# A change to a kernel

A Trainium2 kernel in raw Bass. Each change is traced through the code before it is run; then its result is given, and at the end why.

## The inputs

From the reference program:

~~~python
D_MODEL = 1024
BATCH = 1
SEQ = 1024
DEPTH = 1
A_HEADS = 4
A_HEAD_DIM = 64
A_WIDTH = A_HEADS * A_HEAD_DIM
A_DECAY_LORA = 64
A_ICL_LORA = 64
A_GATE_LORA = 128
A_LN_EPS = 64e-5
B_HEADS = 4
B_HEAD_DIM = 64
B_WIDTH = B_HEADS * B_HEAD_DIM
B_CONV = 4
B_CHUNK = 128
C_Q_HEADS = 8
C_KV_HEADS = 2
C_HEAD_DIM = 64
C_WIDTH = C_Q_HEADS * C_HEAD_DIM
C_KV_WIDTH = C_KV_HEADS * C_HEAD_DIM
WINDOW = 128
C_BLOCK = 128
N_BRANCH = 3
N_GROUPS = 4
EXPERTS_PER_GROUP = 8
N_EXPERTS = N_GROUPS * EXPERTS_PER_GROUP
TOP_K = 2
D_EXPERT = 512
MOE_BLOCK = 128
EPS = 1e-6
ADA_GATE_INIT = 0.5
A_SIZES = (A_WIDTH, A_WIDTH, A_WIDTH, A_DECAY_LORA, A_ICL_LORA, A_GATE_LORA)
A_SHIFT_WIDTH = sum(A_SIZES)
REST_SIZES = (B_WIDTH, B_WIDTH, B_WIDTH, B_WIDTH, B_HEADS, B_HEADS,
              C_WIDTH, C_KV_WIDTH, C_KV_WIDTH, N_BRANCH * D_MODEL)
N_IN = A_SHIFT_WIDTH + sum(REST_SIZES)
kernel_name = 'hybrid_rwkv7_mlstm_swa_hmoe_block'
~~~

The reference program's inputs, by name, type and shape:

~~~text
x: float32 [1, 1024, 1024]
c: float32 [1, 1024]
w_ada: float32 [1, 1024, 6144]
b_ada: float32 [1, 6144]
norm1_g: float32 [1, 1024]
norm2_g: float32 [1, 1024]
w_in: float32 [1, 1024, 5896]
mu_a: float32 [1, 1024]
w0_a: float32 [1, 256]
w2_a: float32 [1, 64, 256]
a0_a: float32 [1, 256]
a2_a: float32 [1, 64, 256]
g2_a: float32 [1, 128, 256]
kk_a: float32 [1, 256]
ka_a: float32 [1, 256]
rk_a: float32 [1, 4, 64]
lnx_g_a: float32 [1, 256]
lnx_b_a: float32 [1, 256]
conv_w_b: float32 [1, 4, 512]
conv_b_b: float32 [1, 512]
bi_b: float32 [1, 4]
bf_b: float32 [1, 4]
hn_g_b: float32 [1, 4, 64]
qn_g_c: float32 [1, 64]
kn_g_c: float32 [1, 64]
sink_c: float32 [1, 8]
w_br_a: float32 [1, 256, 1024]
w_br_b: float32 [1, 256, 1024]
w_br_c: float32 [1, 512, 1024]
w_out: float32 [1, 1024, 1024]
w_rg: float32 [1, 1024, 4]
b_rg: float32 [1, 4]
w_re: float32 [1, 1024, 32]
b_re: float32 [1, 32]
w_e_in: float32 [1, 32, 1024, 1024]
w_e_out: float32 [1, 32, 512, 1024]
~~~

## The kernel

This version passes the check below. Parts that the changes do not touch are left out, as marked.

~~~python
import concourse.bass as bass
from concourse import mybir
from contextlib import ExitStack
T, D = 1024, 1024
P = 128
NT, KT = T // P, D // P
H, N = 4, 64
CH = 8
NG, NE, TOPK, DE = 4, 32, 2, 512
CAP = 96
NX = (T * TOPK - 1) // CAP
NB = NE + NX
# ... lines 13 to 15 left out
KAPPA = 0.6065306597126334
BIG = 1e30
def hybrid_block(nc, I, out, dram):
    f32, i32 = mybir.dt.float32, mybir.dt.int32
    ALU, ACT, AX = mybir.AluOpType, mybir.ActivationFunctionType, mybir.AxisListType.X
    ds, ts = bass.ds, bass.ts
    x1_d, xn_d, yslot_d, gates_d, ga_d, mp_d = dram
    ctx = ExitStack()
    with ctx:
        SB = ctx.enter_context(nc.sbuf_tensor("arena", [P, 52992], f32))[:, :]
        PS = [ctx.enter_context(nc.psum_tensor(f"bank{i}", [P, 512], f32))[:, :] for i in range(8)]
        sems = {}
        def sem(name):
            if name not in sems:
                sems[name] = ctx.enter_context(nc.semaphore(name))
            return sems[name]
        def view(off, *dims):
            n = 1
            for d in dims:
                n *= d
            v = SB[:, off:off + n]
            if len(dims) == 2:
                v = v.rearrange("p (a b) -> p a b", a=dims[0])
            if len(dims) == 3:
                v = v.rearrange("p (a b c) -> p a b c", a=dims[0], b=dims[1])
            return v
# ... lines 42 to 53 left out
        PA = view(16384, 8, T)
# ... lines 55 to 62 left out
        CS = view(TMP0, 2, 9, 129)
        KK = view(TMP0 + 2322, 2, T)
        BA = view(TMP0 + 4370, 2, T)
        TMP1 = TMP0 + 6418
        RAW = [view(TMP1, 1028), view(TMP1 + 1028, 1028)]
        at = [TMP1 + 2056]
# ... lines 69 to 76 left out
        ident, ones = small(P), small(P)
# ... lines 78 to 95 left out
        w0c, a0c, kkc, kac, rkc = (vcol(2) for _ in range(5))
# ... lines 97 to 108 left out
        acc = small(512)
# ... lines 110 to 118 left out
        def btmp(*dims):
# ... lines 120 to 124 left out
            assert b0[0] <= TMP1
# ... lines 126 to 137 left out
        assert b0[0] <= TMP0 + 5416
# ... lines 139 to 146 left out
        def atmp(*dims):
            n = 1
            for d in dims:
                n *= d
            if a0_[0] <= 32768 < a0_[0] + n:
                a0_[0] = 36864
            if 36864 < a0_[0] < TMP0 < a0_[0] + n:
                a0_[0] = 26624
            v = view(a0_[0], *dims)
            a0_[0] += n
            assert a0_[0] <= TMP0 and (a0_[0] <= 28672 or n + a0_[0] > 28672)
            return v
        a_sm = atmp(H, 4, P)
        a_lo = [atmp(H, N) for _ in range(6)]
        a_T, a_Tt = atmp(H, N), atmp(H, N)
# ... lines 162 to 167 stand in the diff
        a_sg = view(TMP1 + 256, P)
        a_wr = view(TMP1 + 384, 2, P)
        a_e = view(TMP1 + 640, 2, 129)
        a_ei = view(TMP1 + 898, 2, P)
# ... lines 172 to 181 stand in the diff
        k_rn = [view(31744, T), view(36864, T)]
        MT = [HT[:, c] for c in range(8)]
        GA = [view(TMP0 + T * c, T) for c in range(6)] + [view(26624, T), view(27648, T)]
        YT = [PA[:, 0], PA[:, 1], QK[:, 0], QK[:, 1], QC[:, 0], QC[:, 1], QC[:, 2], QC[:, 3]]
# ... lines 186 to 193 left out
        def rtmp(*dims):
# ... lines 195 to 199 left out
            assert r0_[0] <= TMP1 + 2056
# ... lines 201 to 228 left out
        def bc(ap, n):
            return ap.unsqueeze(2).to_broadcast([ap.shape[0], ap.shape[1], n])
        def mm(o, l, r, start=True, stop=True):
            return nc.tensor.matmul(o, l, r, start=start, stop=stop)
        V, A, G, E = nc.vector, nc.scalar, nc.gpsimd, nc.tensor
        TT, TS, STT = V.tensor_tensor, V.tensor_scalar, V.scalar_tensor_tensor
# ... lines 235 to 289 left out
        def _(sp):
# ... lines 291 to 324 left out
            def columns(dst, o, c):
                sp.dma_start(dst, w_in[:, :, ds(o + P * c, P)]).then_inc(sem("fill_w"), 16)
# ... lines 327 to 335 left out
            def first_gate(c):
                sp.wait_ge(sem("ga_out"), 2 * c)
                sp.dma_start(ga_d[ds(c - 1, 1)].rearrange("o p n -> (o p) n"), ga_o).then_inc(sem("part_st"), 16)
# ... lines 339 to 342 left out
            def weights_c(c):
                columns(FW, OFF_G + 2 * D, c)
                for a in range(2):
                    sp.dma_start(FWC[64 * a:64 * a + 64], w_brc[a, :, :, ds(P * c, P)]).then_inc(sem("fill_w"), 16)
            def weights_b(c):
                sp.dma_start(FWB, w_in[:, :, ds(OFF_G + D + P * c, P)]).then_inc(sem("fill_wb"), 16)
                sp.dma_start(FBB, w_brb[:, :, ds(P * c, P)]).then_inc(sem("fill_wb"), 16)
# ... lines 350 to 353 left out
            def part(c):
                sp.wait_ge(sem("m_added"), 2 * c)
                sp.dma_start(mp_d[ds(c - 1, 1)].rearrange("o p n -> (o p) n"), mp).then_inc(sem("part_st"), 16)
# ... lines 357 to 363 left out
            sp.wait_ge(sem("mix_done"), 3 * NT)
# ... lines 365 to 376 left out
            sp.wait_ge(sem("m_added"), 2 * NT + 2)
# ... lines 378 to 436 left out
        def _(pool):
            chain = [0]
            def link(ins):
                chain[0] += 1
                ins.then_inc(sem("pool_step"), 1)
                pool.wait_ge(sem("pool_step"), chain[0])
# ... lines 443 to 489 left out
            def attn(c, first=False):
                if not first:
                    pool.wait_ge(sem("c_scores"), c)
                G.tensor_copy(c_k, KC[:, ds(P * c, 2 * P)])
                G.tensor_copy(c_q, QC[:, :, ts(c, P)]).then_inc(sem("mix_staged"), 1)
            attn(0, True)
            with pool.Fori(1, NT) as c:
# ... lines 497 to 500 left out
            def mlstm(c, first=False):
# ... lines 502 to 505 left out
                G.tensor_copy(b_v[:, :, 0:64], VO[:, ds(c, 1), 0:256].rearrange("p o (h n) -> p (o h) n", h=H))\
                    .then_inc(sem("mix_staged"), 1)
                pool.wait_ge(sem("b_exp"), c + 1)
                G.tensor_tensor(b_e, b_e, U.unsqueeze(1).to_broadcast([P, H, P]), ALU.mult).then_inc(sem("b_masked"), 1)
            mlstm(0, True)
            with pool.Fori(1, NT) as c:
# ... lines 512 to 522 stand in the diff
                for q in range(6):
# ... lines 524 to 535 stand in the diff
                G.tensor_tensor(MT[c][:, hs], MT[c][:, hs], GA[c][:, hs], ALU.add).then_inc(sem("m_added"), 1)
            pool.wait_ge(sem("o_mm"), 2)
            link(G.iota(r_i4, pattern=[[1, NG]], base=0, channel_multiplier=0, allow_small_or_imprecise_dtypes=True))
            G.iota(r_io, pattern=[[1, NE]], base=0, channel_multiplier=0, allow_small_or_imprecise_dtypes=True)\
# ... lines 540 to 546 left out
            def gather(e, s, wait):
                G.tensor_copy(i_ix[s], i_tab[:, ds(e, 1)]).then_inc(sem("ix_set"), 1)
# ... lines 549 to 557 left out
            with pool.Fori(1, NE // 2) as i:
# ... lines 559 to 563 left out
            with pool.If(n_extra > 0):
                with pool.Fori(0, NX) as j:
                    with pool.If(n_extra > j):
                        pool.wait_ge(sem("extra_go"), j + 1)
                        G.tensor_copy(i_ix[2], i_tab[:, ds(NE + j, 1)]).then_inc(sem("ix_set"), 1)
# ... lines 569 to 587 left out
        def _(pe):
            pe.wait_ge(sem("setup_pool"), CONSTS)
            pe.wait_ge(sem("vecs_in"), 16 * len(vec_rows))
            E.transpose(PS[7][:, 0:NV], vrow[0:NV, :], ident[0:NV, 0:NV]).then_inc(sem("vecs_T"), 1)
# ... lines 592 to 703 left out
            def attn(c, first=False):
                pe.wait_ge(sem("mix_staged"), c + 1)
# ... lines 706 to 726 left out
                pe.wait_ge(sem("mix_y"), c + 1)
                for i in range(4):
                    ins = E.transpose(PS[0][:, ts(i, P)], c_y[:, 2 * i:2 * i + 2, :].rearrange("p a n -> p (a n)"), ident)
                ins.then_inc(sem("mix_yT"), 1)
# ... lines 731 to 733 left out
            pe.wait_ge(sem("mix_done"), NT)
# ... lines 735 to 746 left out
            def mlstm(c, first=False):
                pe.wait_ge(sem("mix_staged"), NT + c + 1)
# ... lines 749 to 766 left out
                for h in range(H):
                    a, p = h % 2, h // 2
                    ins = mm(PS[7][64 * a:64 * a + 64, ds(65 * p, 65)], b_kt[:, ts(h, N)], b_wv[:, h, :])
# ... lines 770 to 772 left out
                for h in range(H):
                    ins = mm(PS[4][:, ds(65 * h, 65)], b_sw[:, h, :], b_v[:, h, :])
                ins.then_inc(sem("b_num"), 1)
                fill(c, first, 8, 16)
                pe.wait_ge(sem("mix_y"), NT + c + 1)
                for p in range(2):
                    ins = E.transpose(PS[3][:, ts(2 + p, P)], b_hh[:, 2 * p:2 * p + 2, :].rearrange("p a n -> p (a n)"), ident)
                ins.then_inc(sem("mix_yT"), 1)
            mlstm(0, True)
            with pe.Fori(1, NT) as c:
                mlstm(c)
            pe.wait_ge(sem("mix_done"), NT + NT)
            pe.wait_ge(sem("setup_act"), A_TANH)
            q = 0
            for p in range(2):
                for half in range(2):
# ... lines 789 to 791 left out
                    mm(PS[2 * (q % 2)], w2a2[0:64, ts(p, P)], PA[0:64, 6, hs])
                    mm(PS[2 * (q % 2) + 1], w2a2[64:128, ts(p, P)], PA[64:128, 6, hs]).then_inc(sem("a_lora"), 1)
# ... lines 794 to 800 left out
            def side(c, first, j0, j1):
                for n, k, n_of in fill_sums[j0:j1]:
                    hs, third = slice(512 * (n % 2), 512 * (n % 2) + 512), n < 2
                    if k == 0:
                        if n == 0:
                            pe.wait_ge(sem("fill_w"), 16 * 2 * NT + 48 * c + 48)
                        if n == 2:
                            pe.wait_ge(sem("fill_wb"), 32 * c + 32)
                        if n or not first:
                            pe.wait_ge(sem("m_sg"), 4 * c + n)
                    if k == 8 and (n or not first):
                        pe.wait_ge(sem("m_prod"), 4 * c + n)
                    if k < 8:
                        ins = mm(PS[6], (FW if third else FWB)[:, k, :], HT[:, k, hs], k == 0, k == 7)
                    else:
                        w, y = (FWC, YT[4:8]) if third else (FBB, YT[2:4])
# ... lines 817 to 824 stand in the diff
                    E.transpose(PS[0][:, ts(p, P)], a_ar[:, p, 0, :], ident)
                    E.transpose(PS[0][:, ts(2 + p, P)], a_bk[:, p, 0, :], ident)
                    E.transpose(PS[1][:, ts(p, P)], a_bk[:, p, 1, :], ident)
                    ins = E.transpose(PS[1][:, ts(2 + p, P)], a_v[:, p, :], ident)
                ins.then_inc(sem("a_tr"), 1)
                for p in range(2):
                    for k in range(2):
                        for a, rows in enumerate(halves):
                            ins = mm(PS[2 + 2 * p + a][:, ts(k, 256)], a_bk[rows, p, k, :],
# ... lines 834 to 839 stand in the diff
                        side(c, first, 4 + 4 * q, 6 + 4 * q)
                    if q < 6:
                        pe.wait_ge(sem("a_lo"), 12 * c + 2 * q + 2)
# ... lines 843 to 845 left out
                    for h in range(H):
                        if q == 6:
                            ins = mm(PS[2][halves[1], ts(h, N)], a_sm[halves[0], h, 0, halves[1]], a_T[halves[0], h, :])
                            continue
                        for b in halves:
                            ins = mm(PS[2][b, ts(h, N)], a_lo[q][b, h, :], a_T[b, h, :] if q else id64[b])
                    ins.then_inc(sem("a_A1"), 1)
                    if q:
                        side(c, first, 6 + 4 * q, 8 + 4 * q)
# ... lines 855 to 867 left out
                        ins.then_inc(sem("a_Pt"), 1)
                pe.wait_ge(sem("a_tok"), c + 1)
                for h in range(H):
# ... lines 871 to 877 stand in the diff
                pe.wait_ge(sem("a_Zs"), c + 1)
                pe.wait_ge(sem("a_Tt"), 7 * c + 7)
                for h in range(H):
                    ins = mm(PS[2][:, ts(h, P)], a_full[:, h, :], a_AZ[:, h, :])
                ins.then_inc(sem("a_WU"), 1)
                side(c, first, 32, 34)
                pe.wait_ge(sem("a_WUs"), c + 1)
                for h in range(H):
                    a, p = h % 2, h // 2
                    rows = slice(64 * a, 64 * a + 64)
                    mm(PS[3][rows, ts(p, P)], a_WU[:, h, 0:N], a_sm[:, h, 1, :])
                    ins = mm(PS[4][rows, ts(p, N)], a_WU[:, h, 0:N], a_tok[:, 0, ts(h, N)])
                for h in range(H):
                    a, p = h % 2, h // 2
                    rows = slice(64 * a, 64 * a + 64)
                    mm(PS[5][rows, ds(256 + 64 * p, N)], a_tok[:, 1, ts(h, N)], a_tok[:, 2, ts(h, N)], True, False)
                    ins = mm(PS[5][rows, ds(256 + 64 * p, N)], a_tok[:, 0, ts(h, N)], a_WU[:, h, N:P], False, True)
# ... lines 895 to 900 stand in the diff
                    o = PS[1][:, ts(h, N)]
                    mm(o, a_sm[:, h, 3, :], a_tok[:, 2, ts(h, N)], True, False)
                    mm(o, a_sm[:, h, 1, :], a_WU[:, h, N:P], False, True)
                for h in range(H):
                    a, p = h % 2, h // 2
                    rows = slice(64 * a, 64 * a + 64)
                    mm(PS[3 + a][:, ts(p, N)], a_wr[rows, p, :], a_st[rows, p, :])
# ... lines 908 to 920 stand in the diff
                    pe.wait_ge(sem("m_prod"), 4 * NT)
                else:
                    pe.wait_ge(sem("m_prod"), 4 * NT + n - 3)
# ... lines 924 to 926 left out
            pe.wait_ge(sem("m_added"), 2 * NT + 16)
            pe.wait_ge(sem("m_prod"), 4 * NT + 16)
            pe.wait_ge(sem("merge_w"), 48)
            def router(t):
                pe.wait_ge(sem("x_norm"), NT + t + 1)
                for k in range(KT):
                    ins = E.transpose(PS[4 + k // 4][:, ts(k % 4, P)], o_n[t % 2][:, ts(k, P)], ident)
# ... lines 934 to 961 left out
            def xT(e, s):
                for k in range(KT):
                    ins = E.transpose(PS[k // 4][:, ts(k % 4, CAP)], e_xs[s][0:CAP, ts(k, P)], ident[0:CAP, 0:CAP])
# ... lines 965 to 1015 left out
            with pe.Fori(1, NE // 2) as i:
# ... lines 1017 to 1022 left out
                pe.wait_ge(sem("y_out"), 2 * (e - 1))
# ... lines 1024 to 1032 left out
                pe.wait_ge(sem("y_out"), 2 * e)
# ... lines 1034 to 1037 left out
            pe.wait_ge(sem("y_out"), 2 * (NE - 1))
            second(1)
            n_extra = pe.value_load(i_ex[0:1, NX:NX + 1], min_val=0, max_val=NX)
            with pe.If(n_extra > 0):
                with pe.Fori(0, NX) as j:
                    with pe.If(n_extra > j):
# ... lines 1044 to 1054 left out
                        pe.wait_ge(sem("y_out"), 2 * (NE + j))
# ... lines 1056 to 1061 left out
        def _(act):
            chain = [0]
            def link(ins):
                chain[0] += 1
                ins.then_inc(sem("act_step"), 1)
                act.wait_ge(sem("act_step"), chain[0])
# ... lines 1068 to 1074 left out
            def squares(t):
# ... lines 1076 to 1079 left out
                A.activation(ss[:, t:t + 1], ss[:, t:t + 1], ACT.Sqrt, scale=1.0 / D, bias=EPS).then_inc(sem("x_ss"), 1)
            for t in range(4):
                squares(t)
            for n in range(2):
                act.wait_ge(sem("ada_sum"), n + 1)
                A.activation(ada_r[n][0:1, :], PS[7 - 2 * n][0:1, :], ACT.Copy).then_inc(sem("setup_act"), 1)
            act.wait_ge(sem("setup_dve"), MOD1)
            for t in range(NT):
                act.wait_ge(sem("x_used"), t + 1)
                for k in range(4):
                    ins = A.activation(HT[:, k, ts(t, P)], PS[2 * (t % 2)][:, ts(k, P)], ACT.Identity,
                                       scale=sc1[:, k:k + 1], bias=sh1[:, k:k + 1])
# ... lines 1092 to 1102 left out
            def c_root(i):
                if i:
                    act.wait_ge(sem("c_normed"), i)
                for half in range(2):
                    act.wait_ge(sem("c_ss"), 2 * i + half + 1)
                    A.activation(c_rs[half], PS[2 + half], ACT.Sqrt, scale=1.0 / N, bias=EPS).then_inc(sem("c_rs"), 1)
# ... lines 1109 to 1117 left out
            def row(n):
# ... lines 1119 to 1121 left out
                A.activation(rowb[0:1, :], PS[7][0:1, :], ACT.Copy).then_inc(sem("row"), 1)
# ... lines 1123 to 1163 left out
            def attn(c):
# ... lines 1165 to 1167 left out
                A.activation(c_es, c_es, ACT.Exp).then_inc(sem("c_p"), 1)
                act.wait_ge(sem("c_pT"), 4 * c + 2)
                A.activation(c_pT[:, 0:4, :], PS[2], ACT.Copy)
                A.activation(c_pT[:, 4:8, :], PS[3], ACT.Copy).then_inc(sem("c_pT_out_a"), 1)
                act.wait_ge(sem("mix_yT"), c + 1)
                A.activation(QC[:, :, ts(c, P)], PS[0].rearrange("p (i n) -> p i n", i=4), ACT.Copy).then_inc(sem("mix_done"), 1)
            with act.Fori(0, NT) as c:
# ... lines 1175 to 1178 left out
            def mlstm(c, first=False):
# ... lines 1180 to 1182 left out
                A.activation(b_k, QK[:, 2:4, ts(c, P)], ACT.Copy, scale=N ** -0.5).then_inc(sem("b_k"), 1)
                act.wait_ge(sem("b_scores"), c + 1)
                A.activation(b_kt, PS[3][:, 0:256], ACT.Copy).then_inc(sem("b_kt"), 1)
                act.wait_ge(sem("b_arg"), c + 1)
                A.activation(b_e, b_e, ACT.Exp, scale=-1.0).then_inc(sem("b_exp"), 1)
# ... lines 1188 to 1190 left out
                A.activation(ga_o[:, 0:512], PS[5], ACT.Copy).then_inc(sem("ga_out"), 1)
                root(b_ms, c + 1)
                act.wait_ge(sem("fill"), F_B + 2 * c + 2)
                A.activation(ga_o[:, 512:1024], PS[6], ACT.Copy).then_inc(sem("ga_out"), 1)
                act.wait_ge(sem("mix_yT"), NT + c + 1)
                A.activation(QK[:, 0:2, ts(c, P)], PS[3][:, 256:512].rearrange("p (a n) -> p a n", a=2), ACT.Copy)\
                    .then_inc(sem("mix_done"), 1)
            mlstm(0, True)
            with act.Fori(1, NT) as c:
                mlstm(c)
            act.wait_ge(sem("a_shift"), 8)
            A.activation(PA[0:64, 6], PA[0:64, 6], ACT.Tanh).then_inc(sem("setup_act"), 1)
# ... lines 1203 to 1210 left out
            A.activation(PA[:, 7], PA[:, 7], ACT.Sigmoid).then_inc(sem("setup_act"), 1)
# ... lines 1212 to 1217 left out
            for p in range(2):
                A.activation(k_rn[p], k_rn[p], ACT.Exp, scale=-0.5).then_inc(sem("root_done"), 2)
            act.wait_ge(sem("setup_act"), A_GSIG)
            act.wait_ge(sem("a_prep"), 1)
            def gate(c, n, first=False):
                act.wait_ge(sem("fill"), F_A + 8 * c + 2 * n + 1)
# ... lines 1224 to 1242 stand in the diff
                    b = slice(0, P) if q < 6 else halves[1]
                    A.activation(a_A1[b], PS[2][b, 0:256].rearrange("p (h n) -> p h n", h=H), ACT.Copy).then_inc(sem("a_A1s"), 1)
                    if q == 3:
                        gate(c, 1, first)
                act.wait_ge(sem("a_Z"), c + 1)
                A.activation(a_AZ[:, :, N:P], PS[5][:, 0:256].rearrange("p (h n) -> p h n", h=H), ACT.Copy).then_inc(sem("a_Zs"), 1)
# ... lines 1249 to 1262 stand in the diff
            for t in range(NT):
                act.wait_ge(sem("o_x1"), t + 1)
                act.dma_start(x1_t[t], o_x[t % 2]).then_inc(sem(f"rows_st{t % 2}"), 16)
# ... lines 1266 to 1268 left out
                A.activation(ss[:, t:t + 1], ss[:, t:t + 1], ACT.Sqrt, scale=1.0 / D, bias=EPS).then_inc(sem("o_ss"), 1)
# ... lines 1270 to 1272 left out
                for k in range(4):
                    ins = A.activation(o_hT[:, k, :], PS[4][:, ts(k, P)], ACT.Identity, scale=sc2[:, k:k + 1], bias=sh2[:, k:k + 1])
                ins.then_inc(sem("xT_a"), 1)
            for n, v in enumerate((r_g4[1].rearrange("p a b -> p (a b)"), r_8[5])):
                act.wait_ge(sem("r_arg"), n + 1)
                A.activation(v, v, ACT.Exp).then_inc(sem("r_exp"), 1)
            act.wait_ge(sem("router_dve"), SLOTS_KNOWN)
            def xT_out(e, s):
                act.wait_ge(sem("xs_used"), e + 1)
                for k in range(KT):
                    ins = A.activation(e_xT[s][:, k, :], PS[k // 4][:, ts(k % 4, CAP)], ACT.Identity,
                                       scale=sc2[:, k:k + 1], bias=sh2[:, k:k + 1])
                ins.then_inc(sem("e_xT"), 1)
            def hT_out(e):
                act.wait_ge(sem("hT"), e + 1)
                A.activation(e_hT, PS[2][:, 0:4 * CAP].rearrange("p (k n) -> p k n", k=4), ACT.Copy).then_inc(sem("e_hT"), 1)
# ... lines 1289 to 1295 left out
            def store_rows(b, y, stored):
                rows = ys_b[ds(b, 1)].rearrange("o p n -> (o p) n")
                act.dma_start(rows[0:CAP, 0:768], y[0:CAP, :]).then_inc(stored, 16)
                act.dma_start(rows[0:CAP, 768:D].rearrange("(t p) n -> p t n", p=QT),
                              y[CAP:P, :].rearrange("p (t n) -> p t n", t=3)).then_inc(stored, 16)
            def store(e, s):
                act.wait_ge(sem("y_out"), 2 * e + 2)
# ... lines 1303 to 1310 left out
            with act.Fori(1, NE // 2) as i:
# ... lines 1312 to 1330 left out
            with act.If(n_extra > 0):
                with act.Fori(0, NX) as j:
                    with act.If(n_extra > j):
# ... lines 1334 to 1336 left out
                        act.wait_ge(sem("y_out"), 2 * (NE + j) + 2)
# ... lines 1338 to 1350 left out
        def _(dve):
            chain = [0]
            dsem = sem("dve_step")
            def link(ins):
                chain[0] += 1
                ins.then_inc(dsem, 1)
                dve.wait_ge(dsem, chain[0])
            def body_link(per_turn, c, turns=NT, begin=0):
                n = [0]
                def f(ins):
                    n[0] += 1
                    ins.then_inc(dsem, 1)
                    dve.wait_ge(dsem, c * per_turn + begin + n[0])
                f.n = n
                return f
# ... lines 1366 to 1373 left out
            def norm(t):
# ... lines 1375 to 1377 left out
                TS(XB[t % 4], XB[t % 4], r, None, ALU.mult).then_inc(sem("x_norm"), 1)
# ... lines 1379 to 1443 left out
            STT(g48(g_ax), gif[:, :, 4:8], -1.0, gif[:, :, 4:8], ALU.mult, ALU.max).then_inc(sem("gates_dve"), 1)
            dve.wait_ge(sem("gates_act"), G_LN)
            STT(g48(g_lf), gif[:, :, 4:8], 0.0, g48(g_t), ALU.min, ALU.subtract).then_inc(sem("gates_dve"), 1)
# ... lines 1447 to 1449 left out
            TT(g48(g_Z), gif[:, :, 0:4], g48(PS[6][:, 0:32]), ALU.subtract).then_inc(sem("gates_dve"), 1)
# ... lines 1451 to 1454 left out
            TS(g_D[0:32, :], ident[0:32, 0:32], g_cm[0:32, 127:128], None, ALU.mult).then_inc(sem("gates_dve"), 1)
# ... lines 1456 to 1468 left out
            TS(g_mr[0:32, :], g_cm[0:32, :], g_mc[0:32, 0:1], None, ALU.max).then_inc(sem("gates_dve"), 1)
# ... lines 1470 to 1473 left out
            chain0 = chain[0]
            def attn(c, row):
                lk = body_link(6, c, begin=chain0)
# ... lines 1477 to 1486 left out
                TT(c_es, sinkb, c_mx, ALU.subtract).then_inc(sem("c_nm"), 1)
# ... lines 1488 to 1500 left out
                ins.then_inc(sem("mix_y"), 1)
# ... lines 1502 to 1506 left out
                STT(pa, pa, mu[:, ds(c, 1)], RAW[0][:, 3:3 + T], ALU.mult, ALU.add).then_inc(sem("a_shift"), 1)
# ... lines 1508 to 1511 left out
            dve.wait_ge(sem("mix_done"), NT)
# ... lines 1513 to 1516 left out
            chain0 = chain[0]
            def mlstm(c):
                lk = body_link(11, c, begin=chain0)
                dve.wait_ge(sem("mix_staged"), NT + c + 1)
                TT(b_wv, b_v, bc(g_w[:, ts(c, 4)], 65), ALU.mult).then_inc(sem("b_wv"), 1)
# ... lines 1522 to 1538 left out
                for h in range(H):
                    a, p = h % 2, h // 2
                    rows = slice(64 * a, 64 * a + 64)
# ... lines 1542 to 1545 left out
                lk(TT(b_h, b_h, PS[4][:, 0:260].rearrange("p (h n) -> p h n", h=H), ALU.add))
                lk(STT(b_d, b_h[:, :, 64], -1.0, b_h[:, :, 64], ALU.mult, ALU.max))
                lk(TT(b_d, b_d, g_emt[:, ts(c, 4)], ALU.max))
                lk(V.reciprocal(b_rd, b_d))
                lk(TT(b_hh, b_h[:, :, 0:64], bc(b_rd, 64), ALU.mult))
                lk(TT(b_sq, b_hh, b_hh, ALU.mult))
                lk(V.tensor_reduce(out=b_ms, in_=b_sq, axis=AX, op=ALU.add))
                root_by_act(TS(b_ms, b_ms, 1.0 / N, EPS, ALU.mult, ALU.add), c + 1)
                lk(V.reciprocal(b_ms, b_ms))
                lk(TT(b_hh, b_hh, bc(b_ms, 64), ALU.mult))
                lk(TT(b_hh, b_hh, hng.rearrange("p (h n) -> p h n", h=H), ALU.mult))
                TT(b_hh, b_hh, VO[:, ds(c, 1), 256:512].rearrange("p o (h n) -> p (o h) n", h=H), ALU.mult).then_inc(sem("mix_y"), 1)
            with dve.Fori(0, NT) as c:
                mlstm(c)
            chain[0] += 11 * NT
            dve.wait_ge(sem("mix_done"), NT + NT)
            dve.wait_ge(sem("a_sig"), 8)
            V.memset(CS[:, :, :, 0:1], 0.0)
            V.memset(CS[:, :, 8, 1:129], 0.0)
            for p in range(2):
                for c in range(NT):
                    ins = V.tensor_tensor_scan(out=CS[:, p, c, 1:129], data0=ones, data1=KK[:, p, ts(c, P)], initial=0.0,
                                               op0=ALU.mult, op1=ALU.add)
                link(ins)
                TS(KK[:, p], PA[:, 2 + p], kkc[:, p:p + 1], None, ALU.mult).then_inc(sem("a_kk"), 1)
# ... lines 1571 to 1573 left out
            for q in range(4):
                p, hs = q // 2, slice(512 * (q % 2), 512 * (q % 2) + 512)
                link(TS(tmp, BA[:, p, hs], kac[:, p:p + 1], kac1[:, p:p + 1], ALU.mult, ALU.add))
                link(TT(PA[:, 2 + p, hs], PA[:, 2 + p, hs], tmp, ALU.mult))
                dve.wait_ge(sem("a_ss"), q + 1)
                TS(k_rn[p][:, hs], PS[4 + q], 1e-24, None, ALU.max).then_inc(sem("root_asked"), 1)
# ... lines 1580 to 1585 left out
            V.memset(a_st, 0.0).then_inc(sem("a_prep"), 1)
            dve.wait_ge(sem("a_prep"), 1)
            chain0 = chain[0]
            def gated(c, n, first=False):
                dve.wait_ge(sem("fill"), F_A + 8 * c + 2 * n + 2)
                dve.wait_ge(sem("m_sg"), 4 * c + n + 1)
                if n == 0:
                    dve.wait_ge(sem("part_st"), 16 * NT + 16 * c)
                if n == 3 or (n == 2 and not first):
# ... lines 1595 to 1616 stand in the diff
                idb = id64.unsqueeze(1).to_broadcast([P, H, N])
                def blocks(bank):
                    return PS[bank][:, 0:256].rearrange("p (h n) -> p h n", h=H)
                for q in range(7):
                    if q == 0:
                        dve.wait_ge(sem("a_lo"), 12 * c + 2)
                        TT(a_Tt, a_lo[0], idb, ALU.add).then_inc(sem("a_Tt"), 1)
# ... lines 1624 to 1634 left out
                            ins = TT(a_full[b, :, b], a_Tt[b], blocks(4)[b], ALU.add)
                    else:
                        ins = V.tensor_copy(a_full[halves[0], :, halves[1]], blocks(4)[halves[0]])
# ... lines 1638 to 1662 stand in the diff
                lk(TT(a_y2, a_y, a_y, ALU.mult))
                lk(V.tensor_reduce(out=a_t4, in_=a_y2, axis=AX, op=ALU.add))
                root_by_act(TS(a_t4, a_t4, 1.0 / N, A_EPS, ALU.mult, ALU.add), ROOT_A + 1 + c)
                lk(V.reciprocal(a_t4, a_t4))
# ... lines 1667 to 1684 stand in the diff
                dve.wait_ge(sem("m_sg"), 4 * NT + n // 2 + 1)
                ga = GA[n // 2][:, ts(n % 2, 512)]
                TT(ga, ga, PS[n % 4], ALU.mult).then_inc(sem("m_prod"), 1)
# ... lines 1688 to 1691 left out
            def router(t):
                dve.wait_ge(sem("x_used"), NT + t + 1)
                for k in range(4, 8):
                    ins = TS(o_hT[:, k, :], PS[5][:, ts(k - 4, P)], sc2[:, k:k + 1], sh2[:, k:k + 1], ALU.mult, ALU.add)
# ... lines 1696 to 1698 left out
            for t in range(NT):
# ... lines 1700 to 1710 left out
                TS(o_n[t % 2], o_x[t % 2], r, None, ALU.mult).then_inc(sem("x_norm"), 1)
# ... lines 1712 to 1721 left out
            TT(r_g4[1], gl, bc(gmx, 4), ALU.subtract).then_inc(sem("r_arg"), 1)
            i4 = r_i4.unsqueeze(1).to_broadcast([P, NT, NG])
            i32_ = r_io.unsqueeze(1).to_broadcast([P, NT, NE])
            link(TT(r_g4[0], gl, bc(gmx, 4), ALU.is_lt))
            link(STT(r_g4[0], r_g4[0], 99.0, i4, ALU.mult, ALU.add))
            link(V.tensor_reduce(out=gi, in_=r_g4[0], axis=AX, op=ALU.min))
            link(TT(r_g4[2], i4, bc(gi, 4), ALU.not_equal))
            em4 = r_em.rearrange("p t (g e) -> p t g e", g=NG)
            for g in range(NG):
                ins = STT(em4[:, :, g, :], bc(r_g4[2][:, :, g], 8), -BIG, r_lg[:, :, 4 + 8 * g:12 + 8 * g], ALU.mult, ALU.add)
# ... lines 1732 to 1743 left out
            TT(te, l2, l1, ALU.subtract).then_inc(sem("r_arg"), 1)
# ... lines 1745 to 1797 left out
            def y_out(e, s, wait):
                for u in range(2):
                    dve.wait_ge(sem("y"), 2 * e + u + 1)
                    if u == 0 and wait is not None:
                        dve.wait_ge(sem(f"y_st{s}"), wait)
                    cols = slice(512 * u, 512 * u + (512, 256)[u])
                    TT(e_y[s][:, cols], PS[5 + u][:, 0:(512, 256)[u]], gt2[:, cols], ALU.mult).then_inc(sem("y_out"), 1)
# ... lines 1805 to 1829 left out
            for t in range(NT):
# ... lines 1831 to 1833 left out
                STT(f_x[t], y1, w2[:, t:t + 1], f_x[t], ALU.mult, ALU.add).then_inc(sem("f_sum"), 1)
# ... lines 1835 to 1839 left out
    arrays, I = {}, {}
# ... lines 1841 to 1843 left out
        I[name] = nc.dram_tensor(f"in_{name}", a.shape, mybir.dt.from_np(a.dtype), kind="ExternalInput").ap()
# ... lines 1845 to 1853 left out
~~~

## The check

Each version is built for the chip and then run in the instruction-level simulator with its race detector on. The run must end, and the outputs must be finite and agree with the reference within bounds. A version can fail by a data race, a semaphore race, a deadlock, NaN or inf, wrong values, a read of memory that it has not written, or a refusal by the build. The simulator fills memory that was never written with NaN and refuses most reads of bytes that still belong to an earlier tile. The race detector takes semaphore waits and drains, with what follows from them, as order. Queue order serves between TensorE's matmuls and transposes, except in the row-tile case below; on another engine it does not order a compute instruction's write after an earlier compute instruction's read, whatever the distance. It also counts as data races, when nothing orders them, two engines on one PSUM bank and 32-partition quadrant, reads included; two matmuls from different row tiles of one tiling mode into one bank and quadrant; and two Pool instructions in which different Q7 cores both read or both write the same 16 partitions, the cores being counted from each operand's start partition. A wait on an engine's compute instruction covers its earlier compute instructions. Most reads of SBUF or PSUM bytes last written under another tensor's name are refused, padding included.

## Change 1, to the kernel above

~~~diff
--- before.py
+++ after.py
@@ -162,6 +162,7 @@
         a_A1, a_AZ, a_WU = atmp(H, N), atmp(H, P), atmp(H, P)
         a_tok = atmp(3, 256)
         a_full = atmp(H, P)
+        a_gt = atmp(256)
         halves = (slice(0, N), slice(N, P))
         a_ar, a_bk = atmp(2, 2, P), atmp(2, 2, P)
         a_v, a_rk = atmp(2, P), view(TMP1, 2, P)
@@ -172,10 +173,11 @@
         a_qs = view(TMP1 + 1154, 2, N)
         a_st = view(TMP1 + 1282, 2, N)
         a_gs = view(TMP1 + 1410, 2, N)
-        a_nb, a_g = view(TMP1 + 1538, 2), view(TMP1 + 1540, 2)
+        a_nb, a_g = view(TMP1 + 1538, 2), [view(TMP1 + 1540, 2), view(TMP1 + 1814, 2)]
         a_pb = view(TMP1 + 1542, 2)
         a_y = view(TMP1 + 1544, H, N)
         a_t4, a_m4, a_bon = view(TMP1 + 1800, H), view(TMP1 + 1804, H), view(TMP1 + 1808, H)
+        a_bv = acc[:, 256:512].rearrange("p (h n) -> p h n", h=H)
         a_y2 = acc[:, 0:256].rearrange("p (h n) -> p h n", h=H)
         a_sgt = view(TMP1 + 1812, 2)
         k_sq = [view(30720, 512), view(31232, 512), RAW[0][:, 0:512], RAW[1][:, 0:512]]
@@ -512,11 +514,16 @@
                 mlstm(c)
             pool.wait_ge(sem("slots_zero"), 16 * NX)
             pool.wait_ge(sem("a_prep"), 1)
+            def staged(c):
+                if c:
+                    pool.wait_ge(sem("a_tr"), c)
+                    pool.wait_ge(sem("a_lo"), 12 * c)
+                G.tensor_copy(a_v, PA[:, 4:6, ts(c, P)]).then_inc(sem("mix_staged"), 1)
             def tmix(c, first=False):
+                pool.wait_ge(sem("a_sm"), 4 * c + 4)
+                pool.wait_ge(sem("mix_staged"), 2 * NT + c + 1)
                 if not first:
-                    pool.wait_ge(sem("a_tr"), c)
-                G.tensor_copy(a_v, PA[:, 4:6, ts(c, P)]).then_inc(sem("mix_staged"), 1)
-                pool.wait_ge(sem("a_sm"), 4 * c + 4)
+                    pool.wait_ge(sem("m_added"), 2 * c)
                 if not first:
                     pool.wait_ge(sem("a_A1"), 7 * c)
                     pool.wait_ge(sem("a_Tt"), 7 * c)
@@ -524,12 +531,14 @@
                     for b in halves:
                         G.tensor_tensor(a_lo[q][b], a_sm[b, :, 0, b], lvl[b, q, b].unsqueeze(1).to_broadcast([N, H, N]),
                                         ALU.mult).then_inc(sem("a_lo"), 1)
+                if c < NT - 1:
+                    staged(c + 1)
                 for half in range(2):
                     pool.wait_ge(sem("m_prod"), 4 * c + 3 + half)
                     G.tensor_tensor(mp[:, ts(half, 512)], mp[:, ts(half, 512)], m_t, ALU.add).then_inc(sem("m_added"), 1)
-            tmix(0, True)
-            with pool.Fori(1, NT) as c:
-                tmix(c)
+            staged(0)
+            for c in range(NT):
+                tmix(c, c == 0)
             for n in range(16):
                 c, hs = n // 2, slice(512 * (n % 2), 512 * (n % 2) + 512)
                 pool.wait_ge(sem("m_prod"), 4 * NT + n + 1)
@@ -817,8 +826,7 @@
                         ins = mm(PS[7], w[:, k - 8, :], y[k - 8][:, hs], k == 8, k == n_of - 1)
                     if k == 7 or k == n_of - 1:
                         ins.then_inc(sem("fill"), 1)
-            def tmix(c, first=False):
-                side(c, first, 0, 4)
+            def scores(c):
                 pe.wait_ge(sem("a_abkr"), c + 1)
                 pe.wait_ge(sem("mix_staged"), 2 * NT + c + 1)
                 for p in range(2):
@@ -834,6 +842,16 @@
                                      a_ar[rows, p].rearrange("p a n -> p (a n)"))
                             if k:
                                 ins.then_inc(sem("a_scores"), 1)
+            def y_turned(c):
+                pe.wait_ge(sem("mix_y"), 2 * NT + c + 1)
+                for p in range(2):
+                    ins = E.transpose(PS[0][:, ts(p, P)], a_y[:, 2 * p:2 * p + 2, :].rearrange("p a n -> p (a n)"), ident)
+                ins.then_inc(sem("mix_yT"), 1)
+            def tmix(c, first=False):
+                side(c, first, 0, 4)
+                if c:
+                    pe.wait_ge(sem("a_tok"), c + 1)
+                    y_turned(c - 1)
                 side(c, first, 4, 8)
                 for q in range(7):
                     if q:
@@ -871,7 +889,8 @@
                     ins = mm(PS[5][:, ts(h, N)], a_sm[:, h, 2, :], a_tok[:, 2, ts(h, N)])
                 ins.then_inc(sem("a_Z"), 1)
                 pe.wait_ge(sem("a_rk"), c + 1)
-                pe.wait_ge(sem("a_sg"), c + 1)
+                pe.wait_ge(sem("a_sg"), 2 * c + 1)
+                pe.wait_ge(sem("mix_done"), 2 * NT + c)
                 for p in range(2):
                     mm(PS[0][:, ds(256 + 2 * p, 2)], a_rk[:, p, :], hd2)
                 mm(PS[1][:, 256:512], a_sg, g2s).then_inc(sem("a_gb"), 1)
@@ -895,6 +914,7 @@
                 ins.then_inc(sem("a_GS"), 1)
                 side(c, first, 34, 36)
                 pe.wait_ge(sem("a_Qs"), c + 1)
+                pe.wait_ge(sem("a_sg"), 2 * c + 2)
                 if not first:
                     pe.wait_ge(sem("a_state"), c)
                 for h in range(H):
@@ -908,13 +928,13 @@
                     ins = mm(PS[3 + a][rows, ts(2 + p, N)], a_qs[rows, p, :], a_st[rows, p, :])
                 ins.then_inc(sem("a_Y"), 1)
                 side(c, first, 36, 44)
-                pe.wait_ge(sem("mix_y"), 2 * NT + c + 1)
-                for p in range(2):
-                    ins = E.transpose(PS[0][:, ts(p, P)], a_y[:, 2 * p:2 * p + 2, :].rearrange("p a n -> p (a n)"), ident)
-                ins.then_inc(sem("mix_yT"), 1)
-                pe.wait_ge(sem("mix_done"), 2 * NT + c + 1)
+                if c < NT - 1:
+                    scores(c + 1)
+            scores(0)
             for c in range(NT):
                 tmix(c, c == 0)
+            y_turned(NT - 1)
+            pe.wait_ge(sem("mix_done"), 2 * NT + NT)
             pe.wait_ge(sem("merge_w"), 16)
             for n in range(16):
                 if n < 4:
@@ -1224,19 +1244,26 @@
                 if n >= 2 or not first:
                     act.wait_ge(sem("m_prod"), 4 * c + n - 1)
                 A.activation(m_sg[n % 2], PS[6], ACT.Sigmoid).then_inc(sem("m_sg"), 1)
-            def tmix(c, first=False):
+            def y_out(c):
+                act.wait_ge(sem("mix_yT"), 2 * NT + c + 1)
+                A.activation(PA[:, 0:2, ts(c, P)], PS[0][:, 0:256].rearrange("p (a n) -> p a n", a=2), ACT.Copy)\
+                    .then_inc(sem("mix_done"), 1)
+            def decays(c):
                 act.wait_ge(sem("a_nb"), c + 1)
                 for p in range(2):
                     A.activation(a_e[:, p, :], CS[:, p, ds(c, 1), :].rearrange("p o n -> p (o n)"), ACT.Exp,
                                  scale=-KAPPA, bias=a_nb[:, p:p + 1])
                     A.activation(a_ei[:, p, :], CS[:, p, ds(c, 1), 1:129].rearrange("p o n -> p (o n)"), ACT.Exp,
                                  scale=KAPPA, bias=a_pb[:, p:p + 1])
-                A.activation(a_g, a_sgt, ACT.Exp, scale=-KAPPA).then_inc(sem("a_e"), 1)
+                A.activation(a_g[c % 2], a_sgt, ACT.Exp, scale=-KAPPA).then_inc(sem("a_e"), 1)
                 A.activation(a_sg, PA[:, 7, ts(c, P)], ACT.Copy).then_inc(sem("a_sg"), 1)
+            def tmix(c, first=False):
                 act.wait_ge(sem("a_tr"), c + 1)
                 A.activation(a_AZ[:, :, 0:N], PS[0][:, 0:256].rearrange("p (h n) -> p h n", h=H), ACT.Copy)
                 A.activation(a_tok[:, 0, :], PS[0][:, 256:512], ACT.Copy)
                 A.activation(a_tok[:, 1:3, :], PS[1].rearrange("p (a n) -> p a n", a=2), ACT.Copy).then_inc(sem("a_tok"), 1)
+                if c:
+                    y_out(c - 1)
                 gate(c, 0, first)
                 for q in range(1, 7):
                     act.wait_ge(sem("a_A1"), 7 * c + q + 1)
@@ -1249,14 +1276,16 @@
                 gate(c, 2, first)
                 act.wait_ge(sem("a_WU"), c + 1)
                 A.activation(a_WU, PS[2].rearrange("p (h n) -> p h n", h=H), ACT.Copy).then_inc(sem("a_WUs"), 1)
+                act.wait_ge(sem("a_gb"), c + 1)
+                A.activation(a_gt, PS[1][:, 256:512], ACT.Copy).then_inc(sem("a_sg"), 1)
+                if c < NT - 1:
+                    decays(c + 1)
                 root(a_t4, ROOT_A + 1 + c)
                 gate(c, 3, first)
-                act.wait_ge(sem("mix_yT"), 2 * NT + c + 1)
-                A.activation(PA[:, 0:2, ts(c, P)], PS[0][:, 0:256].rearrange("p (a n) -> p a n", a=2), ACT.Copy)\
-                    .then_inc(sem("mix_done"), 1)
-            tmix(0, True)
-            with act.Fori(1, NT) as c:
-                tmix(c)
+            decays(0)
+            for c in range(NT):
+                tmix(c, c == 0)
+            y_out(NT - 1)
             for c in range(KT):
                 act.wait_ge(m_in[c % 4][0], m_in[c % 4][1] + 32 * (c // 4) + 32)
                 A.activation(GA[c], GA[c], ACT.Sigmoid).then_inc(sem("m_sg"), 1)
@@ -1595,22 +1624,25 @@
                     dve.wait_ge(sem("m_added"), 2 * c + n - 2)
                 dst = mp[:, ts(n, 512)] if n < 2 else m_t
                 TT(dst, m_sg[n % 2], PS[7], ALU.mult).then_inc(sem("m_prod"), 1)
-            def tmix(c, first=False):
-                lk = body_link(15, c, begin=chain0)
+            def middles(c):
                 mid = CS[:, :, ds(c, 1), 64].rearrange("p a o -> p (a o)")
                 TS(a_pb, mid, -KAPPA, None, ALU.mult)
                 TS(a_nb, mid, KAPPA, None, ALU.mult)
-                lk(TT(a_sgt, CS[:, :, ds(c, 1), 128].rearrange("p a o -> p (a o)"), mid, ALU.subtract))
+                link(TT(a_sgt, CS[:, :, ds(c, 1), 128].rearrange("p a o -> p (a o)"), mid, ALU.subtract))
                 TT(a_sgt, a_sgt, CS[:, :, ds(c + 1, 1), 64].rearrange("p a o -> p (a o)"), ALU.add).then_inc(sem("a_nb"), 1)
+            def bonus_keys(c):
+                for p in range(2):
+                    ins = STT(a_rk[:, p, :], PA[:, p, ts(c, P)], rkc[:, p:p + 1], PA[:, 2 + p, ts(c, P)], ALU.mult, ALU.mult)
+                ins.then_inc(sem("a_rk"), 1)
+            def operands(c):
                 cs = ts(c, P)
-                for p in range(2):
-                    ins = STT(a_rk[:, p, :], PA[:, p, cs], rkc[:, p:p + 1], PA[:, 2 + p, cs], ALU.mult, ALU.mult)
-                ins.then_inc(sem("a_rk"), 1)
                 dve.wait_ge(sem("a_e"), c + 1)
                 STT(a_ar[:, :, 0, :], KK[:, :, cs], -1.0, a_e[:, :, 0:128], ALU.mult, ALU.mult)
                 TT(a_ar[:, :, 1, :], PA[:, 0:2, cs], a_e[:, :, 1:129], ALU.mult)
                 TT(a_bk[:, :, 0, :], BA[:, :, cs], a_ei, ALU.mult)
                 TT(a_bk[:, :, 1, :], PA[:, 2:4, cs], a_ei, ALU.mult).then_inc(sem("a_abkr"), 1)
+            def tmix(c, first=False):
+                lk = link
                 for h in range(H):
                     dve.wait_ge(sem("a_scores"), 4 * c + h + 1)
                     TT(a_sm[:, h], PS[2 + h].rearrange("p (a n) -> p a n", a=4), msk, ALU.mult).then_inc(sem("a_sm"), 1)
@@ -1638,25 +1670,34 @@
                     ins.then_inc(sem("a_Tt"), 1)
                     if q in (1, 4):
                         gated(c, q // 4, first)
+                    if q == 2 and c < NT - 1:
+                        middles(c + 1)
                 gated(c, 2, first)
                 dve.wait_ge(sem("a_GS"), c + 1)
                 TT(a_wr, PS[3][:, 0:256].rearrange("p (a n) -> p a n", a=2), a_ar[:, :, 1, :], ALU.add)
                 TT(a_qs, PS[4][:, 0:128].rearrange("p (a n) -> p a n", a=2), id64.unsqueeze(1).to_broadcast([P, 2, N]), ALU.add)
                 for p in range(2):
-                    ins = TS(a_gs[:, p, :], PS[5][:, ds(256 + 64 * p, N)], a_g[:, p:p + 1], None, ALU.mult)
+                    ins = TS(a_gs[:, p, :], PS[5][:, ds(256 + 64 * p, N)], a_g[c % 2][:, p:p + 1], None, ALU.mult)
                 ins.then_inc(sem("a_Qs"), 1)
                 dve.wait_ge(sem("a_Qs"), c + 1)
+                dve.wait_ge(sem("a_gb"), c + 1)
+                lk(V.tensor_copy(a_bon, PS[0][:, 256:260]))
+                TT(a_bv, a_tok[:, 2, :].rearrange("p (h n) -> p h n", h=H), bc(a_bon, N), ALU.mult)
+                if c < NT - 1:
+                    bonus_keys(c + 1)
                 dve.wait_ge(sem("a_Y"), c + 1)
                 for h in range(H):
                     a, p = h % 2, h // 2
                     rows = slice(64 * a, 64 * a + 64)
-                    ins = STT(a_st[rows, p, :], PS[3 + a][rows, ts(2 + p, N)], a_g[rows, p:p + 1], a_gs[rows, p, :], ALU.mult, ALU.add)
+                    ins = STT(a_st[rows, p, :], PS[3 + a][rows, ts(2 + p, N)], a_g[c % 2][rows, p:p + 1], a_gs[rows, p, :], ALU.mult, ALU.add)
                 ins.then_inc(sem("a_state"), 1)
                 for a in range(2):
                     ins = V.tensor_copy(a_y.rearrange("p (q a) n -> p q a n", a=2)[:, :, a, :],
                                         PS[3 + a][:, 0:128].rearrange("p (q n) -> p q n", q=2))
                 lk(ins)
                 lk(TT(a_y, a_y, PS[1][:, 0:256].rearrange("p (h n) -> p h n", h=H), ALU.add))
+                if c < NT - 1:
+                    operands(c + 1)
                 lk(V.tensor_reduce(out=a_m4, in_=a_y, axis=AX, op=ALU.add))
                 lk(TS(a_m4, a_m4, -1.0 / N, None, ALU.mult))
                 lk(TT(a_y, a_y, bc(a_m4, N), ALU.add))
@@ -1667,18 +1708,14 @@
                 lk(TT(a_y, a_y, bc(a_t4, N), ALU.mult))
                 lk(TT(a_y, a_y, lnxg.rearrange("p (h n) -> p h n", h=H), ALU.mult))
                 lk(TT(a_y, a_y, lnxb.rearrange("p (h n) -> p h n", h=H), ALU.add))
-                dve.wait_ge(sem("a_gb"), c + 1)
-                dve.wait_ge(sem("a_tok"), c + 1)
-                lk(V.tensor_copy(a_bon, PS[0][:, 256:260]))
-                lk(TT(a_y2, a_tok[:, 2, :].rearrange("p (h n) -> p h n", h=H), bc(a_bon, N), ALU.mult))
-                lk(TT(a_y, a_y, a_y2, ALU.add))
-                TT(a_y, a_y, PS[1][:, 256:512].rearrange("p (h n) -> p h n", h=H), ALU.mult).then_inc(sem("mix_y"), 1)
+                lk(TT(a_y, a_y, a_bv, ALU.add))
+                TT(a_y, a_y, a_gt.rearrange("p (h n) -> p h n", h=H), ALU.mult).then_inc(sem("mix_y"), 1)
                 gated(c, 3, first)
-                assert lk.n[0] == 15, lk.n
-            tmix(0, True)
-            with dve.Fori(1, NT) as c:
-                tmix(c)
-            chain[0] += 15 * NT
+            middles(0)
+            bonus_keys(0)
+            operands(0)
+            for c in range(NT):
+                tmix(c, c == 0)
             dve.wait_ge(sem("mix_done"), 2 * NT + NT)
             for n in range(16):
                 dve.wait_ge(sem("m_pair"), n + 1)
~~~

### Trace

**Step 1, hunks.**
- `a_gt = atmp(256)` shifts `a_ar`, `a_bk`, `a_v` up by 256.
- `a_g` becomes two buffers, the second at TMP1+1814. `a_bv` is the upper half of `acc`.
- Pool: `staged(c+1)` moves into turn c, with waits on `a_tr`, `a_lo`, `mix_staged`, `m_added`. The loop is unrolled.
- PE: `scores(c+1)` goes to the end of turn c and `y_turned(c-1)` into turn c. `a_sg` counts two per turn, and there are new `mix_done` waits (PS0 to PS5).
- ACT: `decays(c+1)`, `y_out(c-1)` and the copy PS1[256:512] to `a_gt` move or appear.
- DVE: `middles`, `bonus_keys` and `operands` run one chunk ahead. `lk` becomes `link`, and the bonus product goes to `a_bv`.

**Step 2, space.** The `atmp` sizes are 2048+1536+512+256+512+512+768+512 = 6656, then 256 for `a_gt`, 1024 for `a_ar` and `a_bk`, and 256 for `a_v`, so 8192. The start and TMP0 are left out. With a start of 28672 the first 4096 end at 32768 and the rest starts from 36864; a crossing of TMP0 would go to 26624. No total can be formed. `a_g[1]` covers TMP1+1814 and 1815, just after `a_sgt` (1812, 1813) and inside the old RAW area, whose users precede `a_prep`. Other aliases of `acc[:, 256:512]` are not printed.

**Step 3, Pool.** Does `staged(c+1)` overwrite `a_v` too early? PE reads it only in `scores(c)`, and `a_tr` >= c+1 covers that. The 64-partition `a_lo` writes count cores from partition 64, while the copy is full width: `a_lo` >= 12(c+1) orders these. The next turn's `a_lo` writes come after `mix_staged` 2NT+c+2 and `m_added` 2(c+1), so the copy and the adds are complete. For c=7 no copy intervenes. The adds wait for `m_prod` 31, thus `gated(7,2)`, thus fills issued after PE waited `a_lo` 96. Ordered.

**Step 4, `a_sg`.** Increments: `decays(0)` 1, `a_gt(0)` 2, `decays(1)` 3, `a_gt(1)` 4, up to `a_gt(7)` 16. PE waits 2c+1 before using the `a_sg` tile and 2c+2 before writing PS1[0:256]. The values match at c=0, 3 (7, 8) and 7 (15, 16). ACT is the only incrementer printed. `decays(c+1)` overwrites the tile after ACT has waited `a_gb` c+1, so PE's read is over.

**Step 5, PS0.** In turn c:
- The transposes of `scores(c)` are read by ACT up to `a_tok` c+1.
- PE waits that before `y_turned(c-1)`.
- ACT's `y_out(c-1)` raises `mix_done` to 2NT+c, awaited before the `hd2` matmul.
- DVE reads columns 256:260 after `a_gb`.
- `scores(c+1)` waits `a_abkr` c+2, which DVE issues after that read.

At the end, `y_turned(7)` waits `mix_y` 3NT, covering DVE's last read. No pair is left open.

**Step 6, PS1 to PS5 under `scores(c+1)`.** PS1: ACT's gate copy is covered by `a_sg` 2c+2, and DVE's add of PS1[0:256] stands before `operands(c+1)`. PS2: `a_WUs` was awaited. PS3 and PS4: DVE's last reads are the copies into `a_y`, also before `operands`. PS5: `a_Zs` and the `a_gs` reads are covered. Row tiles: `a_Y` matmuls put row tile 0 in PS3 and row tile 64 in PS4, while `scores` does the reverse. Is queue order all that separates them? No: DVE waits `a_Y`, then raises `a_abkr`, which PE waits on. `scores(0)` now precedes the first `side`, but `a_abkr` 1 follows `a_e` 1 and DVE's `a_ss` reads, so the earlier users are done.

**Step 7, operand tiles.** `operands(c+1)` overwrites `a_ar` after DVE's own read into `a_wr`. Queue order would not serve, yet `dve.wait_ge(sem("a_Qs"), c + 1)` covers the read. PE's reads are covered by `a_scores` 4c+4. `bonus_keys(c+1)` writes `a_rk` after `a_gb` c+1. `a_e` and `a_ei` are rewritten after `a_nb` c+2, which follows `operands(c)`. `middles(c+1)` rewrites `a_nb`, `a_pb` and `a_sgt` after DVE waited `a_e` c+1, whose increment is on the last ACT reader. The linked `a_sgt` subtraction keeps its wait. At c+1=7 the CS index reaches 8, which was memset.

**Step 8, `a_g`, `a_gt`, `a_bv`, `a_tok`.** `a_g[0]` is written for c=0, read through `a_state` 1, and rewritten by `decays(2)` after `a_nb` 3, issued in DVE turn 1. `a_gt(c)`: no DVE wait on `a_sg` exists before its read. DVE waits `a_Y` c+1, and PE waited `a_sg` 2c+2 before that, so the write is visible. Its overwrite follows ACT's `mix_yT` wait for c-1. `a_bv` is ordered by the links around it. `a_tok(c)` is visible through `a_gb`, and overwritten only after `a_tr` c+2, beyond DVE's bonus product. Folding the bonus into `a_bv` leaves the sum unchanged.

**Step 9, `a_y` and PA.** The DVE write of `a_y(c)` follows `a_Y` c+1, later on PE than `y_turned(c-1)`; PE had waited `mix_y`, covering the last DVE write too. `y_out(c)` overwrites only chunk c of PA[:, 0:2], whose DVE readers are past.

**Step 10, deadlock.** DVE `operands(c+1)` needs `a_e` c+2. ACT needs `a_nb` c+2 (given at q=2) and `a_gb` c+1. PE needs `mix_done` 2NT+c, from `y_turned(c-1)`, from `mix_y`, from DVE turn c-1. ACT serves `root(c-1)` and `gate(c-1,3)` before turn c. `gated(c,3)` needs fill 8c+8, issued before `scores(c+1)` on PE, and `m_added` 2c+1, which Pool gives after its early copy. PE's first sums need `m_sg` 4c, from `gate(c-1,3)`. No cycle appears at c=0, 1 or 7. SP's waits in the left-out lines cannot be checked.

**Step 11, counts.** `chain[0]` now advances in each `link`, so dropping `chain[0] += 15 * NT` is consistent with the unrolled loop. The closing `mix_done` waits reach 3NT through `y_out(7)`.

**Step 12, forecast.** No fault was found. The riskiest access is ACT's `a_gt`, read by DVE without a wait on `a_sg`; PE's `pe.wait_ge(sem("a_sg"), 2 * c + 2)` ahead of `a_Y` closes it. What remains is unseen aliasing of `acc` and the exact arena layout. A pass is expected.

Verdict before the run: it passes the check (chance of passing: 85 in 100).

### Result

The version passed the check. It also gave the right result on a Trainium2 chip.

## Why change 1 passed

A near version failed with a data race:

~~~text
RaceCondition: Serialization hazard (Pool instruction with Q7 core 4 reading SBUF partitions 64-79 then Pool instruction with Q7 core 0 reading SBUF partitions 64-79): the earlier instruction is Pool instruction #132 and engine Pool is only synchronized with Pool instructions through #131 when the current instruction issues; two Q7 cores both reading, or both writing, the same 16 SBUF partitions at the same time can corrupt data and hang the Pool engine (seen on trn2 hardware). Make the Pool engine wait for the earlier instruction's completion before it issues the current one.
Earlier instruction:
[cut]
~~~

From that version to this one:

~~~diff
--- before.py
+++ after.py
@@ -522,4 +522,7 @@
             def tmix(c, first=False):
                 pool.wait_ge(sem("a_sm"), 4 * c + 4)
+                pool.wait_ge(sem("mix_staged"), 2 * NT + c + 1)
+                if not first:
+                    pool.wait_ge(sem("m_added"), 2 * c)
                 if not first:
                     pool.wait_ge(sem("a_A1"), 7 * c)
~~~

The easiest place to break is Pool's turn boundary. Both adds of a turn are full width, so core 4 reads partitions 64-79. In the next turn, `a_lo[q][b]` with `b` = 64:128 starts at partition 64, so core 0 reads 64-79.

The deciding rule, from the message and the stated check, is that two Q7 cores must not both read or both write the same 16 partitions unordered.

The new line `pool.wait_ge(sem("m_added"), 2 * c)` makes Pool wait for both adds. Without it, `a_sm` 4c+4 covers the staged copy, since PE's `scores(c)` waited `mix_staged`. It also covers the first add, since DVE waited `m_added` 2(c-1)+1 in `gated(c-1, 3)`. DVE first waits on the second add in turn c: `gated(c, 0)` by way of `part_st`, and `gated(c, 2)` directly. Both come after `a_lo` has started.

The message fits: synchronized through #131, with #132 open. Likely #132 is turn 0's second add, and the current instruction is turn 1's first upper-half `a_lo`. The added `mix_staged` wait repeats an order that `a_sm` already carries. In the other direction, `pool.wait_ge(sem("a_lo"), 12 * c)` inside `staged` separates the half-width products from the next full-width copy.

The trace in hindsight. Step 3 decided it: it named the start-partition counting and the `m_added` 2(c+1) wait before the next turn's `a_lo`, the order the near version lacked. It spoke of writes where the message reports reads; the same wait orders both. Step 12 ranked `a_gt` as riskiest, while the near run points to step 3's place. Its chain also holds: `a_sg` 2c+2 before `a_Y`.

Recounted: the `atmp` total is 8192, `a_sg` ends at 16, `a_lo` at 96.

Step 2 rested on left-out lines for the arena start, TMP0 and aliases of `acc`; step 10 for SP's waits. The pass settles those doubts for this version in the simulator, and the correct chip run agrees.

To carry over. When a Pool loop mixes full-width instructions with ones starting at partition 64, check each switch between them, the turn boundary included, for a wait or an explicit drain that covers the last earlier Pool instruction of the other kind; a wait reaching only the one of that kind before it leaves the hazard open.
